# A change to a kernel

A Trainium2 kernel in raw Bass. Each change is traced through the code before it is run; then its result is given, and at the end why.

## The inputs

From the reference program:

~~~python
D_MODEL = 1024
BATCH = 1
SEQ = 512
DEPTH = 2
DEC_BATCH = 8
DEC_SEQ = 1
PAST_LEN = 4096
PAGE_SIZE = 128
MIX_WIDTH = D_MODEL
A_WIDTH = MIX_WIDTH // 2
B_WIDTH = MIX_WIDTH - A_WIDTH
HEAD_DIM = 128
A_HEADS = A_WIDTH // HEAD_DIM
B_HEADS = B_WIDTH // HEAD_DIM
CONV_W = 4
CHUNK = 64
ROPE_BASE = 10000.0
EPS = 1e-6
L2_EPS = 1e-6
FF_RAW = -(-8 * D_MODEL // 3)
D_FF = -(-FF_RAW // 256) * 256
IN_SIZES = (3 * A_WIDTH, A_WIDTH, A_HEADS, A_HEADS, B_WIDTH, B_WIDTH, B_WIDTH, B_WIDTH)
IN_WIDTH = sum(IN_SIZES)
kernel_name = "hybrid_gdn_retention_decoder_step"
_drawn_inputs = setup_inputs
def setup_inputs(seed: int = 0) -> dict:
    key = jax.random.key(seed)
    ks = jax.random.split(key, 20)
    f32 = jnp.float32
    nrm = lambda k, s, sc: jax.random.normal(k, s, f32) * sc
    return {
        "x_prompt": nrm(ks[0], (BATCH, SEQ, D_MODEL), 1.0),
        "x_sample": nrm(ks[1], (DEC_BATCH, DEC_SEQ, D_MODEL), 1.0),
        "state_conv": nrm(ks[2], (DEPTH, DEC_BATCH, CONV_W - 1, 3 * A_WIDTH), 1.0),
        "state_gdn": nrm(ks[3], (DEPTH, DEC_BATCH, A_HEADS, HEAD_DIM, HEAD_DIM), 0.5),
        "state_ret": nrm(ks[4], (DEPTH, DEC_BATCH, B_HEADS, HEAD_DIM, HEAD_DIM), 1.0),
        "w_in": nrm(ks[5], (DEPTH, D_MODEL, IN_WIDTH), D_MODEL ** -0.5),
        "conv_w": nrm(ks[6], (DEPTH, CONV_W, 3 * A_WIDTH), CONV_W ** -0.5),
        "a_log": jnp.log(jax.random.uniform(ks[7], (DEPTH, A_HEADS), f32, 1.0, 16.0)),
        "dt_bias": nrm(ks[8], (DEPTH, A_HEADS), 0.1),
        "gdn_norm_w": 1.0 + nrm(ks[9], (DEPTH, HEAD_DIM), 0.02),
        "ret_norm_w": 1.0 + nrm(ks[10], (DEPTH, HEAD_DIM), 0.02),
        "w_out": nrm(ks[11], (DEPTH, MIX_WIDTH, D_MODEL), MIX_WIDTH ** -0.5),
        "norm_mix_pre": 1.0 + nrm(ks[12], (DEPTH, D_MODEL), 0.02),
        "norm_mix_post": 1.0 + nrm(ks[13], (DEPTH, D_MODEL), 0.02),
        "norm_ffn_pre": 1.0 + nrm(ks[14], (DEPTH, D_MODEL), 0.02),
        "norm_ffn_post": 1.0 + nrm(ks[15], (DEPTH, D_MODEL), 0.02),
        "w_gate_up": nrm(ks[16], (DEPTH, D_MODEL, 2 * D_FF), D_MODEL ** -0.5),
        "w_down": nrm(ks[17], (DEPTH, D_FF, D_MODEL), D_FF ** -0.5),
    }
def setup_inputs(seed=0):
    import zlib
    import numpy as np
    out = dict(_drawn_inputs(seed))
    spreads = {}
    factors = {}
    for name, (base, spread) in spreads.items():
        noise = np.random.default_rng([zlib.crc32(name.encode()), seed]).standard_normal(out[name].shape)
        drawn = base * np.exp(spread * noise) if base else spread * noise
        out[name] = __import__('jax').numpy.asarray(drawn.astype(out[name].dtype))
    for name, factor in factors.items():
        out[name] = (out[name] * factor).astype(out[name].dtype)
    return out
~~~

## The kernel

This version passes the check below. Parts that the changes do not touch are left out, as marked.

~~~python
import math
import concourse.bass as bass
import numpy as np
from concourse import mybir
from contextlib import ExitStack
def trunk(nc, xT, w_slabs, w_ba, w_rows, dt_bias, a_log, conv_hist, state_gdn, state_ret, c_f32, c_rope,
          c_mask, yT, conv_tail, gdn_prompt, ret_prompt, gdn_sample, ret_sample, a_tmp, x_tmp):
    fp32 = mybir.dt.float32
    fp32r = mybir.dt.float32r
    bf16 = mybir.dt.bfloat16
    ALU = mybir.AluOpType
    ACT = mybir.ActivationFunctionType
    P = 128
    KT = 8
    H = 4
    NB = 8
    CW = 4
    QKV = 3 * H
    FT = 22
# ... lines 20 to 22 left out
    NC = 4
    SEQ = NC * P
    HALF = 2 * P
    NBH = NB // 2
    HC = HALF + NBH
# ... lines 28 to 33 stand in the diff
    NG = NC + NB
    NS, NW = 2, 3
# ... lines 36 to 38 left out
    C_ID, C_ONE, C_LE, C_GT = 0, P, 2 * P, 3 * P
    C_GQ = 4 * P
    C_GV = C_GQ + NC * H
    C_GQ2 = C_GV + NC * H
    C_GEND = C_GQ2 + NC * H
# ... lines 44 to 50 stand in the diff
    R_RN = R_GN + 1
    NR = R_RN + 1
    WIN = CW - 1 + SEQ
# ... lines 54 to 57 left out
    with ctx:
        def sb(name, shape, dt=fp32):
            return ctx.enter_context(nc.sbuf_tensor(name, shape, dt))
# ... lines 61 to 63 left out
        cf = sb("cf", [P, NCF])
        mask = sb("mask", [P, LEVELS, P], bf16)
# ... lines 66 to 79 left out
        beta = sb("beta", [P, NG, H])
# ... lines 81 to 85 left out
        c2 = sb("c2", [P, NC, H])
# ... lines 87 to 92 stand in the diff
        tailT = sb("tailT", [P, QKV, TAIL])
        oD = sb("oD", [P, 2 * H, NB])
        sqd = sb("sqd", [P, 2 * H, NB])
# ... lines 96 to 99 left out
        dn = sb("dn", [P, 2 * H, NB])
# ... lines 101 to 109 left out
        G_F = H * 2 * HC
        U = H * P
        HF = 2 * HC
# ... lines 113 to 117 left out
        A0 = UP0 + 4 * HF
        def at(name, where, off, shape, dt=fp32):
            return nc.alloc_sbuf_tensor_at(name, shape, dt, offset=where + 4 * off)
# ... lines 121 to 130 left out
        vT = at("vT", A0, o, [P, H, SEQ])
# ... lines 132 to 135 left out
        qT = at("qT", A0, o, [P, H, SEQ])
        o += H * SEQ
        rT = at("rT", A0, o, [P, QKV, SEQ])
# ... lines 139 to 145 stand in the diff
        gatesB = at("gatesB", A0, o, [P, H, 2, HC])
        mT0 = at("mT0", A0, o, [P, H, 2, HC])
        o += G_F
# ... lines 149 to 151 left out
        conv = at("conv", A0, o + 2 * (RAW + 1), [P, 2, CONV_N])
        gatesZ = at("gatesZ", A0, o, [P, H, 2, HC])
        assert 4 * HF <= 2 * (RAW + 1 + CONV_N) and G_F <= 2 * (RAW + 1 + CONV_N)
# ... lines 155 to 165 stand in the diff
        bv = at("bv", A0, o, [P, NC, H, P])
        o += NC * U
        S = at("S", A0, o, [P, H, P])
# ... lines 169 to 175 left out
        up = at("up", A0, 2 * FT * HF + HF, [P, 2, HC])
# ... lines 177 to 180 left out
        PS = ctx.enter_context(nc.psum_tensor("PS", [P, 8, 512], fp32))
        def bank4(i):
            return PS[:, i, :].rearrange("p (h n) -> p h n", h=H)
        def pj(slot):
            return PS[:, 2 * slot:2 * slot + 2, 0:HC]
        B_BA, B_G, B_ST, B_SD, B_DR, B_DG, B_QK, B_DN = 0, 64, 96, 128, 192, 224, 288, 352
        ident = cf[:, C_ID:C_ID + P]
        ones = cf[:, C_ONE:C_ONE + P]
        m_le = cf[:, C_LE:C_LE + P]
        m_gt = cf[:, C_GT:C_GT + P]
        ba16 = ss[0:4 * H]
        sqh = sqb[:].rearrange("p s (a n) -> p s a n", a=2)
# ... lines 193 to 199 stand in the diff
            return m.unsqueeze(1).to_broadcast([P, H, P])
        def over_cols(v, n=P):
            return v.unsqueeze(2).to_broadcast([P, v.shape[1], n])
        def halves(ap):
            return ap.rearrange("p (a n) -> p a n", a=2)
        def flat2(ap):
            return ap.rearrange("p a b -> p (a b)")
# ... lines 207 to 210 left out
        names = (
# ... lines 212 to 217 left out
            "g_ready conv_done rv_ready rs_ready bv_ready dkin_ready prod_ready mt_ready a_ready xq_ready pt_ready onR_ready "
# ... lines 219 to 228 stand in the diff
            def __init__(self, eng, own):
# ... lines 230 to 233 left out
            def go(self, ins):
                self.n += 1
                ins.then_inc(self.own, 1)
# ... lines 237 to 270 left out
        def _(sp):
# ... lines 272 to 288 left out
            sp.dma_start(mask[:], c_mask).then_inc(s["mask_loaded"], 16)
            sp.dma_start(histT[:], conv_hist).then_inc(s["hist_loaded"], 16)
            for l in range(DEPTH):
                sp.dma_start(adt[:, l, 0, :], dt_bias[l:l + 1, :].to_broadcast([P, H])).then_inc(s["adt_loaded"], 16)
                sp.dma_start(adt[:, l, 1, :], a_log[l:l + 1, :].to_broadcast([P, H])).then_inc(s["adt_loaded"], 16)
            for l in range(DEPTH):
                for n in range(SLABS):
                    if n == 25:
                        sp.wait_ge(s["a_ready"], (l + 1) * NC)
                        for d in range(NBK):
                            r = slice(d * BL, (d + 1) * BL)
                            sp.dma_start(a_tmp[l, :, d].rearrange("c r j -> r c j"), Ab[r, :, :, r].rearrange("p c h j -> p (c h) j")).then_inc(s["a_stored"], 16)
# ... lines 301 to 314 stand in the diff
                    if n == 42:
                        sp.wait_ge(s["silu_done"], (l + 1) * QKV)
                        sp.dma_start(conv_tail[l], tailT[:]).then_inc(s["tail_stored"], 16)
                    if n == 44:
                        sp.wait_ge(s["s_ready"], (l + 1) * NC)
                        sp.dma_start(gdn_prompt[l], S[:]).then_inc(s["state_stored"], 16)
                        sp.wait_ge(s["srf_ready"], l + 1)
                        sp.dma_start(ret_prompt[l], Sr[:]).then_inc(s["state_stored"], 16)
                    if l * SLABS + n >= 2:
                        slab(l * SLABS + n)
            for a, k0, k1 in Y_PARTS:
                sp.wait_ge(s["h_ready"], nth_norm(DEPTH - 1, 3) + a * KT + k1)
# ... lines 327 to 333 left out
        def _(pool):
# ... lines 335 to 339 left out
            def store_state(l, u):
                w = u // 2
                pool.wait_ge(s["dst_new"], l * 16 + u + 1)
                to = (gdn_sample if w < H else ret_sample)[l, w % H, :, 4 * (u % 2):4 * (u % 2) + 4, :]
                pool.dma_start(to, dst[:, u % 2]).then_inc(s[f"dst{u % 2}_stored"], 16)
            for l in range(DEPTH):
                def read_state(u):
                    if u < 2:
                        for a in range(2):
                            pool.wait_ge(s[f"tile_free{a}"], l * TILES // 2 + 4)
                    else:
# ... lines 351 to 390 stand in the diff
                    nc.gpsimd.tensor_tensor(S[:], S[:], over_cols(egc[:, 1, c, :]), ALU.mult).then_inc(s["s_decayed"], 1)
# ... lines 392 to 404 left out
        def _(pe):
            mm, tr = nc.tensor.matmul, nc.tensor.transpose
# ... lines 407 to 436 left out
            for l in range(DEPTH):
# ... lines 438 to 475 left out
                def proj(steps):
                    for _ in range(steps):
                        t, j = divmod(at_step[0], KT)
                        at_step[0] += 1
                        if j == 0:
                            wait_slab(l, t)
                            wait_tile(l, t)
                        ins = mm6(t % 2, (l * SLABS + t) % NW, j, Xh[:, j], Xl[:, j], j == 0, j == KT - 1)
                        if j == KT - 1:
                            ins.then_inc(s["tile_done"], 1)
# ... lines 486 to 520 left out
                def dec_read(u, i):
                    h, b = (u // 2) % H, 4 * (u % 2) + i
                    if i == 0:
                        pe.wait_ge(s[f"dst{u % 2}_loaded"], 16 * (l * 16 + u // 2 + 1))
                        if u == 0:
                            pe.wait_ge(s["eg_ready"], l + 1)
                        if u in (8, 10, 12, 14):
                            pe.wait_ge(s["silu_done"], l * QKV + 2 * H + h + 1)
                            pe.wait_ge(s["kst_ready"], l + 1)
                    if u < 8:
                        ins = mm(PS[:, 7, B_DR + h * NB + b:B_DR + h * NB + b + 1], dst[:, u % 2, i, :], rD[:, h, b:b + 1], start=True, stop=True)
                    else:
                        at_ = B_DG + (h * NB + b) * 2
                        ins = mm(PS[:, 7, at_:at_ + 2], dst[:, u % 2, i, :], qkvD[:, h:2 * H + h + 1:2 * H, b], start=True, stop=True)
                    if i == 3:
                        ins.then_inc(s["dr_mm"], 1)
# ... lines 537 to 547 stand in the diff
                        pe.wait_ge(s["silu_done"], l * QKV + H)
                        pe.wait_ge(s["rs_ready"], (l + 1) * NC)
                        pe.wait_ge(s["oR_ready"], (l + 1) * NC)
# ... lines 551 to 556 left out
                def stats(i, c):
                    if c == 0:
                        pe.wait_ge(s["sqk_ready"], l * 2 * H + i + 1)
                        if i == H:
                            pe.wait_ge(s["kst_ready"], l + 1)
                    at_ = B_ST + c * 2 * H + (i + H) % (2 * H)
                    ins = mm(PS[:, 7, at_:at_ + 1], sqb[:, i % 2, c * P:(c + 1) * P], ones[:, 0:1], start=True, stop=True)
                    if c == NC - 1:
                        ins.then_inc(s["st_mm"], 1)
# ... lines 566 to 588 left out
                def ret_out(c):
# ... lines 590 to 593 left out
                    else:
                        pe.wait_ge(s["catR_done"], l * NC + c - 1)
                    for h in range(H):
# ... lines 597 to 637 stand in the diff
                    cs = slice(c * P, (c + 1) * P)
# ... lines 639 to 695 left out
                proj(KT // 2)
# ... lines 697 to 731 stand in the diff
                    ins.then_inc(s["w_mm"], 1)
# ... lines 733 to 740 stand in the diff
                    if c == 0:
# ... lines 742 to 748 left out
                for c in range(NC):
                    cs = slice(c * P, (c + 1) * P)
                    if c:
                        pe.wait_ge(s["s_ready"], l * NC + c)
                        for h in range(H):
                            ins = mm(PS[:, 4, h * P:(h + 1) * P], wT[:, c, h, :], S[:, h, :], start=False, stop=True, skip_group_check=True)
                        ins.then_inc(s["vn_mm"], 1)
# ... lines 756 to 762 stand in the diff
                    out_tiles(c + 1, c + 2, S_OR, T_OR, H)
# ... lines 764 to 770 stand in the diff
                    if c:
# ... lines 772 to 854 left out
        def _(act):
# ... lines 856 to 867 left out
            for l in range(DEPTH):
                G0, T0 = l * SLABS, l * TILES
                def square(n, k, src, a=None, l=l):
# ... lines 871 to 891 left out
                    to = sqh[:, k % 2] if a is None else sqh[:, k % 2, a]
# ... lines 893 to 950 left out
                def silu_tile(j):
# ... lines 952 to 955 left out
                    to = (kT, vT, qT)[j // H][:, j % H, :]
                    A(tailT[:, j, :], raw[:, u, SEQ:RAW], ACT.Copy)
                    A(to, conv[:, u, 0:SEQ], ACT.Silu)
                    A(qkvD[:, j, :], conv[:, u, WIN:CONV_N:CW], ACT.Silu).then_inc(s["silu_done"], 1)
                    if j < H or j >= 2 * H:
                        i = j if j < H else j - H
                        act.wait_ge(s["silu_done"], l * QKV + j + 1)
                        if i >= 2:
                            act.wait_ge(s["st_mm"], l * 2 * H + i - 1)
                        A(sqb[:, i % 2, 0:SEQ], to, ACT.Square).then_inc(s["sqk_ready"], 1)
                def k_copy(c):
                    act.wait_ge(s["k_T"], l * NC + c + 1)
                    A(ktok[:, c], bank4((4, 5, 6, 4)[c]), ACT.Copy).then_inc(s["kt_ready"], 1)
                def decays(c):
                    act.wait_ge(s["dec_mm"], l * NC + c + 1)
# ... lines 971 to 978 stand in the diff
                            act.wait_ge(s["adt_loaded"], DEPTH * 32)
# ... lines 980 to 982 left out
                        A(gs[:], gs[:], ACT.Ln, bias=1.0).then_inc(s["gate_exp"], 1)
                    if t == 9:
                        act.wait_ge(s["gst_done"], l + 1)
                        A(adec[:], g[:, NC:NG, :], ACT.Exp)
                        A(egc[:].rearrange("p a c h -> p (a c h)"), PS[:, 7, B_G:B_G + 2 * NC * H], ACT.Exp).then_inc(s["eg_ready"], 1)
# ... lines 988 to 1000 left out
                    if t == 17:
# ... lines 1002 to 1012 left out
                        act.wait_ge(s["kst_ready"], l + 1)
# ... lines 1014 to 1017 left out
                    if t == 19:
                        decays(3)
                        silu_tables()
                        for j in range(H):
                            act.wait_ge(s[f"tile_free{j % 2}"], (T0 + 16 + j) // 2 + 1)
                            A(gatesB[:, j], gatesB[:, j], ACT.Silu).then_inc(s["gB_ready"], 1)
                    if 20 <= t < 28:
                        first_tap(t - 16)
# ... lines 1026 to 1031 stand in the diff
                        A(lrq[:, :, 0:H], sums[:, :, 0:H], ACT.Ln, bias=L2_EPS)
                        step(A(flat2(rqd[:]), PS[:, 7, B_SD:B_SD + 2 * H * NB], ACT.Ln, bias=L2_EPS))
# ... lines 1034 to 1038 left out
                act.wait_ge(s["catR_done"], (l + 1) * NC)
                act.wait_ge(s["catDR_ready"], l + 1)
                for h in range(H):
                    A(Xh[:, H + h], gatesB[:, h], ACT.Copy).then_inc(s["catRh_ready"], 1)
                silu_tables()
# ... lines 1044 to 1051 stand in the diff
                    act.wait_ge(s["o_ready"], l * NC + c + 1)
                    for h in range(H):
# ... lines 1054 to 1059 left out
                def round_cat(c):
                    act.wait_ge(s["cat_done"], l * NC + c + 1)
                    a, cols = heads_of(c)
# ... lines 1063 to 1163 left out
        def _(dve):
# ... lines 1165 to 1173 left out
            for l in range(DEPTH):
# ... lines 1175 to 1242 left out
                def conv_tile(t, between=None):
# ... lines 1244 to 1257 left out
                    dve.wait_ge(s["tap_ready"], l * QKV + j + 1)
                    for w in range(1, CW):
# ... lines 1260 to 1262 left out
                        else:
# ... lines 1264 to 1270 stand in the diff
                        dve.wait_ge(s["dec_mm"], l * NC + c - 1)
                    else:
                        dve.wait_ge(s["rod_mm"], (l + 1) * NC)
                    V.tensor_tensor(din[c], over_heads(m_gt), over_cols(g[:, c, :]), ALU.mult).then_inc(s["dkin_ready"], 1)
                def masked(c):
# ... lines 1276 to 1279 left out
                    V.tensor_tensor(MT[:, c], bank4(6), PT[:, c], ALU.mult).then_inc(s["mt_ready"], 1)
# ... lines 1281 to 1296 stand in the diff
                    dve.wait_ge(s["tO_T"], l * NC + c + 1)
# ... lines 1298 to 1318 stand in the diff
                    if t < 2 * H:
# ... lines 1320 to 1331 left out
                    elif t < 7 * H:
# ... lines 1333 to 1354 stand in the diff
                        for a in range(2):
                            ins = V.tensor_tensor(bad[:, a * NBH:(a + 1) * NBH], ba16[:, a, HALF:HC].unsqueeze(2).to_broadcast([4 * H, NBH, 2 * H]), cf[0:4 * H, C_E8:C_E8 + 2 * H].unsqueeze(1).to_broadcast([4 * H, NBH, 2 * H]), ALU.mult)
# ... lines 1357 to 1373 left out
                    if t == 16:
                        decay_sums(0)
                        decay_sums(1)
                        dve.wait_ge(s["oRsq_ready"], (l + 1) * NC)
                        V.tensor_tensor(nrR[:, 0], nrR[:, 0], cf[:, C_GQ2:C_GQ2 + NC * H], ALU.mult).then_inc(s["nrR_pre"], 1)
                    if t == 17:
# ... lines 1380 to 1383 left out
                        dve.wait_ge(s["kst_ready"], l + 1)
# ... lines 1385 to 1390 stand in the diff
                        masked(1)
# ... lines 1392 to 1394 left out
                    if t == 19:
# ... lines 1396 to 1407 stand in the diff
                        V.tensor_tensor(sqd[:, 0:H], qkvD[:, 2 * H:3 * H], qkvD[:, 2 * H:3 * H], ALU.mult)
                        V.tensor_tensor(sqd[:, H:2 * H], qkvD[:, 0:H], qkvD[:, 0:H], ALU.mult)
                        V.tensor_tensor(dn[:, 0:H], qkvD[:, 2 * H:3 * H], qkvD[:, 0:H], ALU.mult)
                        V.tensor_tensor(dn[:, H:2 * H], rD[:, 0:H], rD[:, H:2 * H], ALU.mult).then_inc(s["prod_ready"], 1)
# ... lines 1412 to 1433 left out
                def decode_cat(gates, hs, row):
                    cols = gates[:].rearrange("p h a n -> p (h a) n")[:, :, HALF:HC]
# ... lines 1436 to 1441 left out
                    V.tensor_tensor(PT[:, c], PT[:, c], bank4(4 + c), ALU.mult).then_inc(s["pt_ready"], 1)
# ... lines 1443 to 1467 left out
                def gate_cat(c):
                    dve.wait_ge(s["oT_T"], l * NC + c + 1)
                    a, cols = heads_of(c)
                    V.scalar_tensor_tensor(gatesZ[:, :, a, cols], bank4(5), prm[:, l, R_GN:R_GN + 1], gatesZ[:, :, a, cols], ALU.mult, ALU.mult).then_inc(s["cat_done"], 1)
                def rest_cat(c):
                    dve.wait_ge(s["cath_ready"], l * NC + c + 1)
                    a, cols = heads_of(c)
# ... lines 1475 to 1558 left out
                def value_block(u):
                    if u >= 2:
                        dve.wait_ge(s["outer_mm"], l * 16 + u - 1)
                    cols = C_E3 + (u // 2 % H) * NB + (u % 2) * 4
                    n = 3 * H * NB
                    V.tensor_tensor(vblks[u % 2], vrows[:, u // 8, :].unsqueeze(1).to_broadcast([n, 4, P]), cf[0:n, cols:cols + 4].unsqueeze(2).to_broadcast([n, 4, P]), ALU.mult).then_inc(s["vblk_ready"], 1)
                def new_state(u):
# ... lines 1566 to 1568 left out
                    to = dst[:, half]
# ... lines 1570 to 1638 left out
def _constants(nc_, heads, seq, nb, past_len=4096, rope_base=10000.0):
    P = 128
    i = np.arange(P)
    gamma = 1.0 - 2.0 ** (-5.0 - np.arange(heads))
    at = np.arange(seq).reshape(nc_, P).T[:, :, None]
    grow = gamma[None, None, :] ** (at + 1.0)
    cols = [np.eye(P), np.ones((P, P)), (i[:, None] <= i[None, :]), (i[:, None] > i[None, :]),
# ... lines 1646 to 1651 stand in the diff
    tok = np.arange(seq, dtype=np.float32)
    new = np.full(nb // 2, past_len, np.float32)
# ... lines 1654 to 1656 left out
    rope = np.stack([np.concatenate([cos, cos]), np.concatenate([-sin, sin])], 1).astype(np.float32)
    rope = np.ascontiguousarray(rope.reshape(P, 2, 2, -1))
# ... lines 1659 to 1665 stand in the diff
    return w.reshape(r // 128, 128, c // 128, 128).transpose(0, 2, 1, 3)
def _slabs(w_in, w_out, w_gate_up, w_down, heads):
    H, out = heads, []
# ... lines 1669 to 1685 left out
def kernel(**inputs):
# ... lines 1687 to 1691 left out
    def add(name, a):
        arrays[name] = np.ascontiguousarray(a)
        args.append(nc.dram_tensor(name, a.shape, mybir.dt.from_np(a.dtype), kind="ExternalInput").ap())
    ins = {n: np.asarray(a) for n, a in inputs.items()}
# ... lines 1696 to 1698 left out
    P, H, kt, half = dim, heads, d // dim, seq // 2
# ... lines 1700 to 1716 left out
    c_f32, rope, mask = _constants(seq // P, H, seq, nb)
# ... lines 1718 to 1740 left out
    return tuple(np.ascontiguousarray(a) for a in (y_prompt, y_sample, conv_prompt, gdn_prompt, ret_prompt, conv_sample, gdn_sample, ret_sample))
~~~

## The check

Each version is built for the chip and then run in the instruction-level simulator with its race detector on. The run must end, and the outputs must be finite and agree with the reference within bounds. A version can fail by a data race, a semaphore race, a deadlock, NaN or inf, wrong values, a read of memory that it has not written, or a refusal by the build. The simulator fills memory that was never written with NaN and refuses most reads of bytes that still belong to an earlier tile.

## Change 1, to the kernel above

~~~diff
--- before.py
+++ after.py
@@ -28,6 +28,7 @@
     LEVELS = 3
     BL = 16
     NBK = P // BL
+    STEPS = 2 * LEVELS
     EPS = 1e-6
     L2_EPS = 1e-6
     SC = float(P) ** -0.5
@@ -44,7 +45,9 @@
     C_GS = C_GEND + H
     C_E3 = C_GS + H
     C_E8 = C_E3 + H * NB
-    NCF = C_E8 + 2 * H
+    C_MS = C_E8 + 2 * H
+    C_MF = C_MS + LEVELS
+    NCF = C_MF + LEVELS
     R_MPRE, R_MPOST, R_FPRE, R_FPOST = 0, KT, 2 * KT, 3 * KT
     R_CONV = 4 * KT
     R_GN = R_CONV + CW * QKV
@@ -87,6 +90,7 @@
         rqs = sb("rqs", [P, NC, H])
         rqs2 = sb("rqs2", [P, NC, H])
         brk = sb("brk", [P, NC, H])
+        brkm = sb("brkm", [P, LEVELS, NC, 2])
         nc1 = sb("nc1", [P, NC, H])
         qkvD = sb("qkvD", [P, QKV, NB])
         rD = sb("rD", [P, QKV, NB])
@@ -139,7 +143,6 @@
         MT = at("MT", A0, o, [P, NC, H, P])
         wT = at("wT", A0, o, [P, NC, H, P])
         PT = at("PT", A0, o + NC * U, [P, NC, H, P])
-        Xinv = at("Xinv", A0, o + 2 * NC * U, [P, NC, H, P])
         Ab = at("Ab", A0, o + 2 * NC * U, [P, NC, H, P])
         kc = at("kc", A0, o + 2 * NC * U, [P, NC, H, P])
         o += QKV * SEQ
@@ -155,11 +158,14 @@
         o += 2 * (RAW + 1 + CONV_N)
         T = at("T", A0, o, [P, 7, H, P])
         oR = at("oR", A0, o + 3 * U, [P, NC, H, P])
-        XT = at("XT", A0, o + 3 * U, [P, NC, H, P])
         Xq = at("Xq", A0, o + 2 * U, [P, BL, BL])
         Aq = at("Aq", A0, o + 2 * U + U // 2, [P, BL, BL])
         tq = at("tq", A0, o, [P, BL * BL])
         XqT = at("XqT", A0, o + U, [P, BL, BL])
+        XX_DIST = o + 3 * U - (2 * G_F + H * SEQ + 2 * NC * U)
+        XX = at("XX", A0, o + 3 * U - XX_DIST, [P, XX_DIST + NC * U])
+        Xinv = XX[:, 0:NC * U].rearrange("p (c h n) -> p c h n", c=NC, h=H)
+        XT = XX[:, XX_DIST:XX_DIST + NC * U].rearrange("p (c h n) -> p c h n", c=NC, h=H)
         o += 7 * U
         ktok = at("ktok", A0, o, [P, NC, H, P])
         o += NC * U
@@ -193,7 +199,18 @@
         din = [T[:, 0], T[:, 1], T[:, 0], T[:, 1]]
         Y = [T[:, 2], Yb[:]]
         vnew = [Xinv[:, 1], Xinv[:, 2]]
+        sec = S
+        B_V = (4, 5, 6, 4)
         vblks = [vblk0[:], vblk[:]]
+        def mixed(c, b, low, up, n):
+            pitch = XX_DIST + NC * U
+            return bass.AP(XX, c * U + low, [[pitch, P], [2 * b, n * P // (2 * b)], [XX_DIST + up - low + b, 2], [1, b]])
+        def firsts(c, b, p, n=1):
+            return mixed(c, b, (2 + p) * P, p * P, n)
+        def seconds(c, b, p, n=1):
+            return mixed(c, b, p * P, (2 + p) * P, n)
+        def in_pairs(ap, b):
+            return ap.rearrange("p (j r i) -> p j r i", r=2, i=b)
         def mT(k):
             return mT0[:, k] if k < H else mT1[:, k - H]
         def over_heads(m):
@@ -219,10 +236,10 @@
             "catR_done catDR_ready catD_ready dsq_ready dcat_ready decode_read y_ready x_new s_ready o_ready osum_ready "
             "on_ready cat_done catX_ready catRX_ready m_ready rows_ready vblk_ready dst_new act_a act_ready c1_ready "
             "k3_ready nrR_pre srf_ready gate_up "
-            "hi_split sq_ready xsq_ready rb_ready xh_ready gate_exp eg_ready rk_ready oR_ready oRsq_ready gB_ready silu_done sqk_ready tap_ready kst_ready "
+            "hi_split sq_ready xsq_ready rb_ready xh_ready gate_exp eg_ready rk_ready oR_ready oRsq_ready gB_ready silu_done second_ready sqk_ready tap_ready kst_ready "
             "kt_ready stat_exp dk_ready nrR_ready gZ_ready wT_ready vn_ready osq_ready orms_ready cath_ready "
             "catRh_ready drms_ready dcath_ready gate_silu ah_ready f_ready "
-            "x_zeroed mtk_ready kc_ready kd_ready s_decayed "
+            "cm_ready x_zeroed mtk_ready kc_ready kd_ready s_decayed "
             "dve_step act_step pool_step").split()
         s = {n: sem(n) for n in names}
         class Steps:
@@ -301,14 +318,14 @@
                     if n == 26:
                         sp.wait_ge(s["a_stored"], (l + 1) * NBK * 16)
                         sp.dma_start(Aq[:], a_tmp[l].rearrange("c d r j -> (c d) r j")).then_inc(s["a_loaded"], 16)
-                    if n == 27:
+                    if n == 30:
                         sp.wait_ge(s["xq_ready"], l + 1)
                         for i, x in enumerate((Xq, XqT)):
                             sp.dma_start(x_tmp[l, i].rearrange("c d r j -> (c d) r j"), x[:]).then_inc(s["xq_stored"], 16)
-                    if n == 28:
+                    if n == 31:
                         sp.wait_ge(s["xq_stored"], (l + 1) * 32)
-                        sp.wait_ge(s["x_zeroed"], (l + 1) * 2)
                         for i, x in enumerate((Xinv, XT)):
+                            sp.wait_ge(s["x_zeroed"], l * 2 + i + 1)
                             for d in range(NBK):
                                 r = slice(d * BL, (d + 1) * BL)
                                 sp.dma_start(x[r, :, :, r].rearrange("p c h j -> p (c h) j"), x_tmp[l, i, :, d].rearrange("c r j -> r c j")).then_inc(s["x_loaded"], 16)
@@ -351,40 +368,47 @@
                         pool.wait_ge(s["dr_mm"], l * 16 + u - 1)
                     load_state(l, u, True)
                 def masked_step(i):
-                    n = l * LEVELS * NC + i
+                    n, k, c = l * STEPS + i, i // 2, 2 * (i % 2)
                     if i < 2:
                         pool.wait_ge(s["mask_loaded"], 16)
                         pool.wait_ge(s["xq_stored"], (l + 1) * 32)
                     else:
                         pool.wait_ge(s["y_mm"], n - 1)
-                    mk = mask[:, i // NC:i // NC + 1, :].to_broadcast([P, H, P])
-                    nc.gpsimd.tensor_tensor(T[:, i % 2], MT[:, i % NC], mk, ALU.mult).then_inc(s["mtk_ready"], 1)
+                    mk = mask[:, k:k + 1, :].unsqueeze(1).to_broadcast([P, 2, 2, P])
+                    to = T[:, i % 2].rearrange("p (c a) n -> p c a n", c=2)
+                    nc.gpsimd.tensor_tensor(to, MT[:, c:c + 2, 2:4], mk, ALU.mult).then_inc(s["mtk_ready"], 1)
                 def keys_scaled(c):
-                    if c == 0:
+                    if c == 1:
                         pool.wait_ge(s["c1_ready"], l + 1)
                         pool.wait_ge(s["kt_ready"], (l + 1) * NC)
-                    pool.wait_ge(s["y_mm"], l * LEVELS * NC + 2 * NC + c + 1)
+                    pool.wait_ge(s["y_mm"], l * STEPS + STEPS - 1 + c // 2)
+                    pool.wait_ge(s["second_ready"], l * STEPS + STEPS - 1 + c // 2)
                     nc.gpsimd.tensor_tensor(kc[:, c], ktok[:, c], over_cols(nc1[:, c, :]), ALU.mult).then_inc(s["kc_ready"], 1)
-                    pool.wait_ge(s["kc_ready"], l * NC + c + 1)
+                def keys_decayed(c):
+                    if c:
+                        pool.wait_ge(s["kc_ready"], l * (NC - 1) + c)
                     nc.gpsimd.tensor_tensor(ktok[:, c], ktok[:, c], over_cols(c2[:, c, :]), ALU.mult).then_inc(s["kd_ready"], 1)
                 for u in range(10):
                     read_state(u)
+                for c in range(NC):
+                    pool.wait_ge(s["a_ready"], l * NC + c + 1)
+                    nc.gpsimd.tensor_tensor(MT[:, c, 2:4], MT[:, c, 2:4], Ab[:, c, 0:2], ALU.add).then_inc(s["cm_ready"], 1)
+                pool.wait_ge(s["cm_ready"], (l + 1) * NC)
                 pool.wait_ge(s["a_stored"], (l + 1) * NBK * 16)
                 nc.gpsimd.memset(Xinv[:].rearrange("p c h n -> p (c h n)"), 0.0).then_inc(s["x_zeroed"], 1)
                 pool.wait_ge(s["tO_T"], (l + 1) * NC)
                 nc.gpsimd.memset(XT[:].rearrange("p c h n -> p (c h n)"), 0.0).then_inc(s["x_zeroed"], 1)
-                for i in range(4):
+                masked_step(0)
+                masked_step(1)
+                for i in range(2, 5):
+                    read_state(2 * i + 6)
+                    read_state(2 * i + 7)
                     masked_step(i)
-                for i in range(4, 8):
-                    if i % 2 == 0:
-                        read_state(i + 6)
-                        read_state(i + 7)
-                    masked_step(i)
-                read_state(14)
-                read_state(15)
-                for i in range(8, 12):
-                    masked_step(i)
-                    keys_scaled(i - 8)
+                masked_step(5)
+                for c in range(1, NC):
+                    keys_scaled(c)
+                for c in range(NC):
+                    keys_decayed(c)
                 for c in range(1, NC):
                     pool.wait_ge(s["qs_mm"], l * (NC - 1) + c)
                     pool.wait_ge(s["s_ready"], l * NC + c)
@@ -537,11 +561,13 @@
                 def v_rows(c):
                     if c == 0:
                         pe.wait_ge(s["silu_done"], l * QKV + 2 * H)
-                        pe.wait_ge(s["x_new"], l * LEVELS * NC + (LEVELS - 1) * NC)
-                    else:
-                        pe.wait_ge(s["bv_ready"], l * NC + c)
-                    for h in range(H):
-                        ins = tr(PS[:, 5, h * P:(h + 1) * P], vT[:, h, c * P:(c + 1) * P], ident)
+                        pe.wait_ge(s["a_ready"], (l + 1) * NC)
+                    elif c < 3:
+                        pe.wait_ge(s["catR_done"], l * NC + c + 2)
+                    else:
+                        pe.wait_ge(s["bv_ready"], l * NC + 1)
+                    for h in range(H):
+                        ins = tr(PS[:, B_V[c], h * P:(h + 1) * P], vT[:, h, c * P:(c + 1) * P], ident)
                     ins.then_inc(s["v_T"], 1)
                 def k_rows(c):
                     if c == 0:
@@ -597,41 +623,42 @@
                         ins = tr(PS[:, 5 + c % 2, h * P:(h + 1) * P], oR[:, c, h, :], ident)
                     ins.then_inc(s["tO_T"], 1)
                 def left(i):
-                    m, c = l * LEVELS * NC + i, i % NC
+                    m, b = l * STEPS + i, BL << i // 2
                     pe.wait_ge(s["mtk_ready"], m + 1)
                     if i == 0:
                         pe.wait_ge(s["x_loaded"], (l + 1) * 2 * NBK * 16)
-                        pe.wait_ge(s["catR_done"], (l + 1) * NC)
+                        pe.wait_ge(s["bv_ready"], (l + 1) * NC)
                     else:
                         pe.wait_ge(s["y_ready"], m)
-                    if i >= NC:
-                        pe.wait_ge(s["x_new"], m - NC + 1)
-                    for h in range(H):
-                        ins = mm(PS[:, 4, h * P:(h + 1) * P], T[:, i % 2, h, :], Xinv[:, c, h, :], start=True, stop=True)
+                    if i >= 2:
+                        pe.wait_ge(s["x_new"], m - 1)
+                    for j in range(4):
+                        ins = mm(PS[:, 4, j * P:(j + 1) * P], T[:, i % 2, j, :], firsts(2 * (i % 2) + j // 2, b, j % 2), start=True, stop=True)
                     ins.then_inc(s["y_mm"], 1)
                 def right(i):
-                    m, c = l * LEVELS * NC + i, i % NC
+                    m = l * STEPS + i
                     pe.wait_ge(s["y_ready"], m + 1)
+                    pe.wait_ge(s["second_ready"], m + 1)
                     if i:
                         pe.wait_ge(s["x_new"], m)
-                    if i < (LEVELS - 1) * NC:
-                        for h in range(H):
-                            mm(PS[:, 5, h * P:(h + 1) * P], XT[:, c, h, :], Y[i % 2][:, h, :], start=True, stop=True)
-                    for h in range(H):
-                        ins = mm(PS[:, 6, h * P:(h + 1) * P], Y[i % 2][:, h, :], XT[:, c, h, :], start=True, stop=True)
+                    at_ = 0 if i // 2 < LEVELS - 1 else P // 2
+                    n = P - at_
+                    for c in range(2):
+                        for p in range(2):
+                            mm(PS[:, 5 + c, p * n:(p + 1) * n], sec[:, 2 * c + p, :], Y[i % 2][:, 2 * c + p, at_:P], start=True, stop=True)
+                        for p in range(2):
+                            ins = mm(PS[:, 5 + c, (2 + p) * n:(3 + p) * n], Y[i % 2][:, 2 * c + p, :], sec[:, 2 * c + p, at_:P], start=True, stop=True)
                     ins.then_inc(s["x_mm"], 1)
                 def step_of_inverse(i):
                     if i:
                         right(i - 1)
-                    if i < LEVELS * NC:
+                    if i < STEPS:
                         left(i)
                 def products(c):
                     if c == 0:
-                        pe.wait_ge(s["y_ready"], (l + 1) * LEVELS * NC)
+                        pe.wait_ge(s["y_ready"], (l + 1) * STEPS)
                     if c == 1:
-                        pe.wait_ge(s["bv_ready"], (l + 1) * NC)
-                    if c == 2:
-                        pe.wait_ge(s["x_new"], (l + 1) * LEVELS * NC)
+                        pe.wait_ge(s["x_new"], (l + 1) * STEPS)
                     if c == 3:
                         pe.wait_ge(s["drms_ready"], l + 1)
                         pe.wait_ge(s["decode_read"], l + 1)
@@ -697,35 +724,33 @@
                 blocks_T(2)
                 proj(KT // 2)
                 blocks_T(3)
+                proj(3 * KT + KT // 2)
                 for c in range(NC):
                     proj(KT // 2)
                     ret_out(c)
-                proj(KT)
-                proj(KT)
-                proj(KT // 2)
-                for i in range(10):
+                v_rows(0)
+                for i in range(11):
                     for b in range(KT // 2):
                         proj(1)
-                        if i in (3, 5, 7, 9):
-                            stats(H + (i - 3) // 2, b)
-                            dec_read(5 + i, b)
-                            dec_read(6 + i, b)
-                    step_of_inverse(i)
-                v_rows(0)
-                pe.wait_ge(s["prod_ready"], l + 1)
-                mm(PS[:, 7, B_SD:B_SD + 2 * H * NB], ones, flat2(sqd[:]), start=True, stop=True)
-                mm(PS[:, 7, B_QK:B_QK + 2 * H * NB], ones, flat2(dn[:]), start=True, stop=True).then_inc(s["sd_mm"], 1)
-                for i in range(10, 13):
-                    proj(KT // 2)
-                    step_of_inverse(i)
-                    v_rows(i - 9)
+                        if i in (1, 3, 5, 7):
+                            stats(H + i // 2, b)
+                            dec_read(7 + i, b)
+                            dec_read(8 + i, b)
+                    if i < 3:
+                        v_rows(i + 1)
+                    elif i < 10:
+                        step_of_inverse(i - 3)
+                    if i == 7:
+                        pe.wait_ge(s["prod_ready"], l + 1)
+                        mm(PS[:, 7, B_SD:B_SD + 2 * H * NB], ones, flat2(sqd[:]), start=True, stop=True)
+                        mm(PS[:, 7, B_QK:B_QK + 2 * H * NB], ones, flat2(dn[:]), start=True, stop=True).then_inc(s["sd_mm"], 1)
                 assert at_step[0] == 32 * KT
                 pe.wait_ge(s["dsq_ready"], l + 1)
                 mm(PS[:, 7, B_DN:B_DN + 2 * H * NB], ones, flat2(dn[:]), start=True, stop=True).then_inc(s["dsum_mm"], 1)
                 for c in range(NC):
                     products(c)
-                for c in range(NC):
-                    pe.wait_ge(s["kc_ready"], l * NC + c + 1)
+                for c in range(1, NC):
+                    pe.wait_ge(s["kc_ready"], l * (NC - 1) + c)
                     pe.wait_ge(s["pt_ready"], l * NC + c + 1)
                     for h in range(H):
                         ins = mm(PS[:, 4 + c, h * P:(h + 1) * P], kc[:, c, h, :], XT[:, c, h, :], start=True, stop=True)
@@ -733,8 +758,10 @@
                 pe.wait_ge(s["catRX_ready"], l + 1)
                 out_tiles(0, 1, S_OR, T_OR, H)
                 def u_rows(c):
-                    pe.wait_ge(s["wT_ready"], l * NC + (1 if c == 0 else NC))
-                    if c:
+                    if c == 0:
+                        pe.wait_ge(s["pt_ready"], l * NC + 1)
+                    else:
+                        pe.wait_ge(s["wT_ready"], (l + 1) * (NC - 1))
                         pe.wait_ge(s["vn_ready"], l * NC + c)
                     for h in range(H):
                         ins = mm(PS[:, 4, h * P:(h + 1) * P], XT[:, c, h, :], bv[:, c, h, :], start=h == 0, stop=c == 0, skip_group_check=True)
@@ -756,7 +783,7 @@
                         if c >= 2:
                             pe.wait_ge(s["cat_done"], l * NC + c - 1)
                         else:
-                            pe.wait_ge(s["wT_ready"], (l + 1) * NC)
+                            pe.wait_ge(s["wT_ready"], (l + 1) * (NC - 1))
                         for h in range(H):
                             ins = mm(PS[:, 5, h * P:(h + 1) * P], qT[:, h, cs], S[:, h, :], start=True, stop=True)
                         ins.then_inc(s["qs_mm"], 1)
@@ -764,7 +791,7 @@
                     pe.wait_ge(s["vn_ready"], l * NC + c + 1)
                     pe.wait_ge(s["kd_ready"], l * NC + c + 1)
                     if c == 0:
-                        pe.wait_ge(s["wT_ready"], (l + 1) * NC)
+                        pe.wait_ge(s["wT_ready"], (l + 1) * (NC - 1))
                     for h in range(H):
                         ins = mm(PS[:, 7, h * P:(h + 1) * P], ktok[:, c, h, :], vnew[c % 2][:, h, :], start=True, stop=True)
                     ins.then_inc(s["ds_mm"], 1)
@@ -971,8 +998,24 @@
                     for h in range(H):
                         ins = A(PT[:, c, h, :], PS[:, 5, h * P:(h + 1) * P], ACT.Exp, bias=lrq[:, c, H + h:H + h + 1])
                     ins.then_inc(s["dk_ready"], 1)
+                def second_blocks(i):
+                    m, b = l * STEPS + i, BL << i // 2
+                    if i == 0:
+                        act.wait_ge(s["state_stored"], l * 32)
+                        act.wait_ge(s["x_loaded"], (l + 1) * 2 * NBK * 16)
+                    else:
+                        act.wait_ge(s["x_mm"], m)
+                    if i >= 2:
+                        act.wait_ge(s["x_new"], m - 1)
+                    for c in range(2):
+                        to = in_pairs(flat2(sec[:, 2 * c:2 * c + 2, :]), b)
+                        ins = A(to, seconds(2 * (i % 2) + c, b, 0, 2), ACT.Copy)
+                    ins.then_inc(s["second_ready"], 1)
                 for t in range(32):
                     hi(G0 + t + NW)
+                    if t >= 27:
+                        for i in ((0,), (1, 2), (3,), (5,), ())[t - 27]:
+                            second_blocks(i)
                     if t == 6:
                         act.wait_ge(s["gate_pre"], l + 1)
                         if l == 0:
@@ -1026,6 +1069,7 @@
                     if 21 <= t < 29:
                         silu_tile(t - 17)
                     if t == 29:
+                        second_blocks(4)
                         exp_tables()
                         act.wait_ge(s["sd_mm"], l + 1)
                         sums = PS[:, 7, B_ST:B_ST + NC * 2 * H].rearrange("p (c t) -> p c t", c=NC)
@@ -1044,8 +1088,8 @@
                 for a in range(2):
                     act.wait_ge(s[f"tile_free{a}"], (T0 + 32) // 2)
                 A(gatesZ[:], gatesZ[:], ACT.Silu).then_inc(s["gZ_ready"], 1)
-                for c in range(NC):
-                    act.wait_ge(s["w_mm"], l * NC + c + 1)
+                for c in range(1, NC):
+                    act.wait_ge(s["w_mm"], l * (NC - 1) + c)
                     A(wT[:, c], bank4(4 + c), ACT.Copy).then_inc(s["wT_ready"], 1)
                 exp_tables()
                 def row_squares(c):
@@ -1264,7 +1308,7 @@
                             ins.then_inc(s["conv_done"], 1)
                 def v_scaled(c):
                     dve.wait_ge(s["v_T"], l * NC + c + 1)
-                    V.tensor_tensor(bv[:, c], bank4(5), over_cols(beta[:, c, :]), ALU.mult).then_inc(s["bv_ready"], 1)
+                    V.tensor_tensor(bv[:, c], bank4(B_V[c]), over_cols(beta[:, c, :]), ALU.mult).then_inc(s["bv_ready"], 1)
                 def decay_sums(c):
                     dve.wait_ge(s["g_ready"], l + 1)
                     if c >= 2:
@@ -1281,16 +1325,18 @@
                 def blocks_scaled(c):
                     dve.wait_ge(s["aT_T"], l * NC + c + 1)
                     V.tensor_tensor(Ab[:, c], bank4(4), over_cols(brk[:, c, :]), ALU.mult).then_inc(s["a_ready"], 1)
-                def solve():
-                    step(V.memset(Xq[:], 0.0))
-                    step(V.memset(Xq[:].rearrange("p r j -> p (r j)")[:, 0:BL * BL:BL + 1], 1.0))
-                    dve.wait_ge(s["a_loaded"], (l + 1) * 16)
-                    for j in range(BL - 1):
+                def solve(j0, j1):
+                    if j0 == 0:
+                        step(V.memset(Xq[:], 0.0))
+                        step(V.memset(Xq[:].rearrange("p r j -> p (r j)")[:, 0:BL * BL:BL + 1], 1.0))
+                        dve.wait_ge(s["a_loaded"], (l + 1) * 16)
+                    for j in range(j0, j1):
                         below, n = slice(j + 1, BL), BL - 1 - j
                         part = tq[:, 0:n * (j + 1)].rearrange("p (r i) -> p r i", r=n)
                         step(V.tensor_tensor(part, Aq[:, below, j:j + 1].to_broadcast([P, n, j + 1]), Xq[:, j:j + 1, 0:j + 1].to_broadcast([P, n, j + 1]), ALU.mult))
                         step(V.tensor_tensor(Xq[:, below, 0:j + 1], Xq[:, below, 0:j + 1], part, ALU.subtract))
-                    V.tensor_copy(XqT[:], Xq[:].rearrange("p r j -> p j r")).then_inc(s["xq_ready"], 1)
+                    if j1 == BL - 1:
+                        V.tensor_copy(XqT[:], Xq[:].rearrange("p r j -> p j r")).then_inc(s["xq_ready"], 1)
                 def gate_ret(c):
                     if c == 0:
                         dve.wait_ge(s["gB_ready"], (l + 1) * H)
@@ -1298,21 +1344,28 @@
                     a, cols = heads_of(c)
                     V.scalar_tensor_tensor(gatesB[:, :, a, cols], bank4(5 + c % 2), prm[:, l, R_RN:R_RN + 1], gatesB[:, :, a, cols], ALU.mult, ALU.mult).then_inc(s["catR_done"], 1)
                 def inverse(i):
-                    m = l * LEVELS * NC
-                    if i < LEVELS * NC:
-                        c = i % NC
+                    m = l * STEPS
+                    if i < STEPS:
+                        c0 = 2 * (i % 2)
                         dve.wait_ge(s["y_mm"], m + i + 1)
-                        V.tensor_tensor(Y[i % 2], bank4(4), over_cols(brk[:, c, :]), ALU.mult).then_inc(s["y_ready"], 1)
+                        V.tensor_tensor(Y[i % 2], bank4(4), over_cols(flat2(brkm[:, i // 2, c0:c0 + 2, :])), ALU.mult).then_inc(s["y_ready"], 1)
                     if i:
-                        c = (i - 1) % NC
+                        c0, b = 2 * ((i - 1) % 2), BL << (i - 1) // 2
                         dve.wait_ge(s["x_mm"], m + i)
-                        if i - 1 >= NC:
-                            dve.wait_ge(s["x_new"], m + i - NC)
+                        if i > 2:
+                            dve.wait_ge(s["x_new"], m + i - 2)
                         else:
                             dve.wait_ge(s["x_loaded"], (l + 1) * 2 * NBK * 16)
-                        if i - 1 < (LEVELS - 1) * NC:
-                            V.tensor_tensor(Xinv[:, c], Xinv[:, c], bank4(5), ALU.subtract)
-                        V.tensor_tensor(XT[:, c], XT[:, c], bank4(6), ALU.subtract).then_inc(s["x_new"], 1)
+                        for c in (c0, c0 + 1):
+                            ps = PS[:, 5 + c - c0]
+                            if 2 * b < P:
+                                dve.wait_ge(s["second_ready"], m + i)
+                                low, up = firsts(c, b, 0, 2), seconds(c, b, 0, 2)
+                                V.tensor_tensor(low, low, in_pairs(ps[:, 0:2 * P], b), ALU.subtract)
+                                ins = V.tensor_tensor(up, up, in_pairs(ps[:, 2 * P:4 * P], b), ALU.subtract)
+                            else:
+                                ins = V.tensor_tensor(XT[:, c, :, b:P], XT[:, c, :, b:P], ps[:, 0:4 * b].rearrange("p (h n) -> p h n", h=H), ALU.subtract)
+                        ins.then_inc(s["x_new"], 1)
                 def ret_normed(c):
                     V.tensor_tensor(oR[:, c], oR[:, c], over_cols(nrR[:, 1, c * H:(c + 1) * H]), ALU.mult).then_inc(s["onR_ready"], 1)
                 for t in range(32):
@@ -1333,22 +1386,20 @@
                         def between():
                             if t == 20:
                                 blocks_scaled(3)
-                            if t in (21, 22):
-                                gate_ret(2 * (t - 21))
-                                gate_ret(2 * (t - 21) + 1)
-                            if t >= 25:
-                                inverse(2 * (t - 25))
+                            for c in {24: (0,), 25: (1,), 26: (3,)}.get(t, ()):
+                                gate_ret(c)
+                            for c in {26: (0,), 27: (2, 3)}.get(t, ()):
+                                v_scaled(c)
                         conv_tile(t, between)
                     else:
                         done(t)
                         if t == 7 * H:
                             dve.wait_ge(s["silu_done"], (l + 1) * QKV)
                         freed(V.tensor_tensor(gatesZ[:, t - 7 * H], pj(t % 2), rb[:], ALU.mult), t)
-                        inverse(2 * (t - 25))
-                        if t >= 30:
-                            v_scaled(2 * (t - 30) + 1)
                     if not (3 * H <= t < 4 * H or 5 * H <= t < 7 * H):
                         lo(G0 + t + NW)
+                    if 28 <= t < 31:
+                        inverse(2 * (t - 28) + 1)
                     if t == 1:
                         dve.wait_ge(s["ba_done"], l + 1)
                         step(V.tensor_tensor(ba16[:], PS[0:4 * H, 6:8, 0:HC], rb[0:4 * H], ALU.mult))
@@ -1385,6 +1436,8 @@
                         dve.wait_ge(s["eg_ready"], l + 1)
                         step(V.tensor_tensor(brk[:], beta[:, 0:NC, :], rq[:, :, H:2 * H], ALU.mult))
                         V.scalar_tensor_tensor(nc1[:], brk[:], -1.0, egc[:, 0], ALU.mult, ALU.mult).then_inc(s["c1_ready"], 1)
+                        for k in range(LEVELS):
+                            step.go(V.scalar_tensor_tensor(brkm[:, k], brk[:, :, 2:4], cf[:, C_MS + k:C_MS + k + 1], cf[:, C_MF + k:C_MF + k + 1].unsqueeze(2).to_broadcast([P, NC, 2]), ALU.mult, ALU.add))
                         masked(0)
                         decay_sums(2)
                     if t == 18:
@@ -1396,12 +1449,14 @@
                         blocks_scaled(1)
                         masked(3)
                         blocks_scaled(2)
-                    if t == 21:
-                        solve()
-                    if 25 <= t < 31:
-                        inverse(2 * (t - 24) - 1)
-                        if t >= 29:
-                            v_scaled(2 * (t - 29))
+                    if 21 <= t < 24:
+                        solve(5 * (t - 21), 5 * (t - 20))
+                    if t == 25:
+                        gate_ret(2)
+                    if t == 26:
+                        v_scaled(1)
+                    if 27 <= t < 31:
+                        inverse(2 * (t - 27))
                     if t == 28:
                         dve.wait_ge(s["silu_done"], (l + 1) * QKV)
                         step.need()
@@ -1646,6 +1701,8 @@
             grow.reshape(P, -1), (P ** -0.5 / grow).reshape(P, -1), (grow ** 2).reshape(P, -1),
             np.broadcast_to(gamma[None, :] ** seq, (P, heads)), np.broadcast_to(gamma[None, :], (P, heads)),
             np.tile(np.eye(heads * nb), (4, 1))[:P], np.tile(np.eye(2 * heads), (P, 1))[:P]]
+    second = np.stack([(i >> k) & 1 for k in range(4, 7)], 1)
+    cols += [second, 1 - second]
     c_f32 = np.concatenate([np.asarray(c, np.float64) for c in cols], 1).astype(np.float32)
     half = P // 2
     inv = np.float32(rope_base) ** (-np.arange(half, dtype=np.float32) / np.float32(half))
@@ -1659,7 +1716,7 @@
     mask = np.zeros((P, 3, P))
     for k in range(4, 7):
         j, r = i[:, None], i[None, :]
-        mask[:, k - 4, :] = (j >> (k + 1) == r >> (k + 1)) & ((r >> k) & 1 == 1) & ((j >> k) & 1 == 0)
+        mask[:, k - 4, :] = (j >> (k + 1) == r >> (k + 1)) & ((r >> k) & 1 != (j >> k) & 1)
     return c_f32, rope, mask
 def _blocks(w):
     r, c = w.shape
~~~

### Trace

**Step 1. Hunks in order.**
- Constants: STEPS = 2·3 = 6; C_MS and C_MF add 6 columns to cf; brkm is new, [P,3,4,2].
- Layout: Xinv and XT become views of one tensor XX, XX_DIST apart.
- Views: sec = S; B_V = (4,5,6,4); mixed/firsts/seconds/in_pairs.
- Semaphores: second_ready (ACT) and cm_ready (Pool) are new.
- SP: x_tmp traffic moves from n = 27/28 to 30/31; x_zeroed is waited for once per tensor.
- Pool: the MT += Ab pass, six masked steps over chunk pairs, keys_scaled for c = 1..3, keys_decayed split off.
- PE: v_rows banks and waits, left/right by pairs, the tail of the schedule, w for c = 1..3, u_rows(0) waits on pt_ready.
- ACT: second_blocks(0..5) in t = 27..30; the wT loop starts at 1.
- DVE: v_scaled banks, solve in three parts, inverse by pairs and at new t, brkm, gate_ret and v_scaled moved.
- Host: columns second and 1 − second; the mask takes both triangles.

**Step 2. Layout and algebra.** firsts(c,b,p) starts at c·U+(2+p)·P, then steps XX_DIST+p·P−(2+p)·P+b. That gives first columns of Xinv[c,2+p] and second columns of XT[c,p]. seconds gives the opposite pair of heads. Partitions come from the first dimension alone, with step one XX row, which the Trainium skill's SBUF page requires. Does one product mix heads? T holds MT of head 2+p at (first, second) and Ab of head p at (second, first). Block-diagonal X makes the cross terms zero. brkm is brk on second rows and 1 on first rows, matching the unscaled MT and the already scaled Ab. The unwanted triangles of MT and Ab must be zero; the masking lines 1276-1279 are left out. Lines 121-130 and 132-135 are left out too, so the literal in XX_DIST cannot be checked against `o` here. On the printed lines the algebra holds.

**Step 3. The last level.** i = 4, 5: b = 64, at_ = 64, n = 64. Banks 5 and 6 receive heads 0..3 at 64-column strides, up to 256. DVE subtracts `ps[:, 0:4 * b]` from XT[:, c, :, 64:128]. The shapes [P,4,64] agree, and Xinv need not be updated there.

**Step 4. Pool.** Does the in-place MT sum race the transposes? It waits `a_ready` l·4+c+1; blocks_scaled(c) itself waits aT_T, so PE has read MT[c]. The memset of Xinv over Ab comes after cm_ready 4 and a_stored. kc[1] over Xinv[1] needs y_mm ≥ 5 and second_ready ≥ 5, covering left(4) and second_blocks(4); kc[2] and kc[3] need 6. These close.

**Step 5. PE schedule.** Projection steps: 28+16+44 = 88 against the old 16+20+40+12 = 88. The 11-trip loop starts at step 212, half way through tile 26. Tile 27 ends in trip 2, tile 28 in trip 4, tile 29 in trip 6, tile 31 in trip 10. Inverse calls:
- trip 3: left(0);
- trip 4: right(0), left(1);
- trip 5: right(1), left(2);
- trip 9: right(5).

right(1) waits `y_ready` ≥ 2 and `second_ready` ≥ 2, then increments x_mm to 2.

**Step 6. ACT order at t = 27 and 28, l = 0.** After hi, the code takes `((0,), (1, 2), (3,), (5,), ())[t - 27]`. At t = 27 second_blocks(0) waits x_loaded 256 and state_stored 0, then raises second_ready to 1; silu_tile(10) follows in the same trip. At t = 28, second_blocks(1) waits x_mm ≥ 1, that is right(0). right(0) needs y_ready 1 (inverse(0), DVE t = 27) and second_ready 1, so it runs. Next second_blocks(2) waits `act.wait_ge(s["x_mm"], m)` with m = 2, that is right(1). Only after it, lower in the same trip, stands `if 21 <= t < 29: silu_tile(t - 17)`, which at t = 28 is silu_tile(11).

**Step 7. What does right(1) depend on?** second_ready 2 is there from second_blocks(1). y_ready 2 comes from inverse(1). The only call with argument 1 is `if 28 <= t < 31: inverse(2 * (t - 28) + 1)` at DVE t = 28; the other line, `inverse(2 * (t - 27))`, gives only even arguments. That call stands after the if/elif/else of the same trip. At t = 28 the else branch runs, since t < 7·H fails with H = 4, and it holds
`if t == 7 * H: dve.wait_ge(s["silu_done"], (l + 1) * QKV)`.
So DVE needs silu_done ≥ 12 before inverse(1).

**Step 8. Can silu_done reach 12 another way?** silu_tile raises it once per tile, in `A(qkvD[:, j, :], ...).then_inc(s["silu_done"], 1)`. Trips 21..28 give j = 4..11, so j = 11, the twelfth, belongs to t = 28 on ACT. It is queued behind second_blocks(2). ACT is strict FIFO by the Trainium skill's ScalarE/TensorE pages, and a wait in its stream holds what follows. The circle is:
- ACT second_blocks(2) waits x_mm 2;
- PE right(1) waits y_ready 2;
- DVE inverse(1) stands behind silu_done 12;
- ACT silu_tile(11) stands behind second_blocks(2).

No DMA or Pool event enters it, so no timing breaks it.

**Step 9. Could anything stop the run earlier?** x_loaded needs the reads of x_tmp into Xinv and XT after x_zeroed, whose increments come from Pool once a_stored and tO_T arrive; neither depends on t = 28. stats(6) in trip 5 needs silu_tile(10), issued at t = 27, so PE does reach right(1). Tile 29 needs tile 27 freed, which DVE does at t = 27. sec = S at layer 0 has no earlier user in the printed lines, and state_stored waits 0.

**Step 10. Remaining places.** u_rows(0) reuses bank 4 after pt_ready 1, when DVE has read products(0). vnew[0] over kc[1] is written under vn_ready, which is listed among ACT's semaphores, after the wT copies; the writer itself is left out. v_rows(3) reuses bank 4 after bv_ready 1. No fault is found in these.

**Step 11. Weighing.** The circle of step 8 holds on every schedule in the first layer, and nothing printed fails before it. The forecast is a deadlock at t = 28: ACT on x_mm, PE on y_ready, DVE on silu_done.

Verdict before the run: it deadlocks (chance of passing: 4 in 100).

### Result

The version deadlocked.

~~~text
DeadlockException: Deadlock detected!
simulate(): machine quiescent with 10 timeline(s) still parked — deadlock:
  Core 0: PE waits for DVE, DVE waits for ACT, ACT waits for PE.
  Core 0: PE is stuck at I-2880 (EventSemaphore, just before kernel.py:648): y_ready (Sem187) is 1 and must be >= 2. DVE I-15688 (TensorTensor, kernel.py:1351) would add 1, but comes 2 instructions after I-15684, where DVE is stuck; 10 more instructions would add to it.
  Core 0: DVE is stuck at I-15684 (TensorTensor, kernel.py:1398): silu_done (Sem218) is 11 and must be >= 12. ACT I-13644 (Activation, kernel.py:986) would add 1, but comes 5 instructions after I-13638, where ACT is stuck; 12 more instructions would add to it.
  Core 0: ACT is stuck at I-13638 (EventSemaphore, just before kernel.py:1012): x_mm (Sem146) is 1 and must be >= 2. PE I-2888 (Matmult, kernel.py:650) would add 1, but comes 8 instructions after I-2880, where PE is stuck; 10 more instructions would add to it.
  Core 0: SP is stuck at I-208 (DMACopy, kernel.py:293): lo_split (Sem160) is 31 and must be >= 32. DVE I-15686 (TensorTensor, kernel.py:1217) would add 1, but comes 1 instruction after I-15684, where DVE is stuck; 180 more instructions would ad
~~~

## Trying a fix

Steps 6 to 8 hold. The message matches: ACT parked on x_mm 1 of 2, PE on y_ready 1 of 2, DVE on silu_done 11 of 12. The repair must issue silu_tile(11) before second_blocks(2); moving only that call keeps DVE's schedule.

~~~diff
--- before.py
+++ after.py
@@ -1015,5 +1015,5 @@
                     hi(G0 + t + NW)
                     if t >= 27:
-                        for i in ((0,), (1, 2), (3,), (5,), ())[t - 27]:
+                        for i in ((0,), (1,), (3,), (5,), ())[t - 27]:
                             second_blocks(i)
                     if t == 6:
@@ -1069,4 +1069,6 @@
                     if 21 <= t < 29:
                         silu_tile(t - 17)
+                    if t == 28:
+                        second_blocks(2)
                     if t == 29:
                         second_blocks(4)
~~~

silu_tile(11) now waits only for st_mm 6, raised in PE trip 3, and for likely conv_done from DVE trip 27. DVE then passes silu_done 12, inverse(1) gives y_ready 2, and right(1) frees second_blocks(2). The order of second_blocks stays 0 to 5, and later steps at trips 29 and 30 close on the printed lines. Counts and memory are unchanged. The risk is a race or wrong value after t = 28, which the deadlock hid. Chance of passing: 80 in 100.

The patched version passed the check.

The run confirms that the cycle is gone and that no race or wrong value stood behind it in the simulator; the patched version was not run on a chip. The patch cures the fault and gives up only the issue of second_blocks(2) ahead of silu_tile(11). "must" is too strong: inverse(1) ahead of DVE's silu_done wait also breaks the cycle. "waits only for st_mm 6" is false: `act.wait_ge(s["silu_done"], l * QKV + j + 1)` stands there too, both after the twelfth increment. Its conv_done is a guess, marked likely.

## Why change 1 failed

A wait in an in-order stream holds every increment queued behind it, so no engine in the awaited chain may need one of those first. The rule comes from the code's semaphores and from the strict FIFO order that the Trainium skill's TensorE page gives for ScalarE and VectorE. The kernel before the change has DVE's silu_done wait too, but its ACT stream has no second_blocks, whose wait on x_mm closes the cycle. A chip would hang as well (not run).

The trace in hindsight. The forecast of a deadlock was right, and steps 6 to 8 decided it. One citation in step 8 is off: for ACT's strict FIFO it names "ScalarE/TensorE pages", while the order stands on the TensorE and PSUM pages. The count of projection steps in step 5 recomputes: 212 + 44 = 256, which is 32 tiles of 8.

The result settles step 9's question whether PE reaches right(1): it stopped there. The patched version settles that steps 2 to 4 and 10 hide no failure in the simulator. Those rested partly on left-out lines: the masking in step 2, what aT_T covers in step 4, the writer of vnew in step 10.

To carry over. When new waits on another engine's results are put into an in-order queue, list the increments still queued behind them and check that no engine in the awaited chain needs one of those first.
